# Output-projection prefetch moved earlier, with mask loading and interleave amounts retuned

A Trainium2 kernel in Tile, reviewed for correctness before it was run.

## The reference

~~~python
import math
import jax, jax.numpy as jnp
from jax import lax
import numpy as np
D_MODEL = 1024
BATCH = 1
SEQ = 2048
DEPTH = 1
D_INNER = D_MODEL
HEAD_DIM = 64
N_HEADS = D_INNER // HEAD_DIM
N_MIXERS = 2
GRID_W = 64
NA_ROWS = 8
NA_COLS = 16
NA_QBLOCK = 16
NA_KBLOCK = NA_QBLOCK + NA_COLS
DIL_PAIRS = ((128, 1), (512, 4), (2048, 16))
N_DIL_GROUPS = len(DIL_PAIRS)
RMS_EPS = 1e-6
NEG_INF = -1e30
kernel_name = "hybrid_natten_dilated_encoder"
def rmsnorm(x, g):
    xf = x.astype(jnp.float32)
    y = xf * lax.rsqrt(jnp.mean(xf * xf, axis=-1, keepdims=True) + RMS_EPS)
    return (y * g.astype(jnp.float32)).astype(x.dtype)
def alibi_slopes(n_heads):
    return jnp.asarray(2.0 ** (-8.0 * (np.arange(n_heads) + 1) / n_heads), dtype=jnp.float32)
def neighbourhood_attention(q, k, v, rpb):
    B, S, H, hd = q.shape
    rows = S // GRID_W
    kh = min(NA_ROWS, rows)
    kw = NA_COLS
    nb = GRID_W // NA_QBLOCK
    scale = 1.0 / math.sqrt(hd)
    qg = q.reshape(B, rows, GRID_W, H, hd)
    kg = k.reshape(B, rows, GRID_W, H, hd)
    vg = v.reshape(B, rows, GRID_W, H, hd)
    blk = np.arange(nb)
    kb_start = np.clip(blk * NA_QBLOCK - kw // 2, 0, GRID_W - NA_KBLOCK)
    col_idx = kb_start[:, None] + np.arange(NA_KBLOCK)[None, :]
    q_col = blk[:, None] * NA_QBLOCK + np.arange(NA_QBLOCK)[None, :]
    q_cstart = np.clip(q_col - kw // 2, 0, GRID_W - kw)
    kcol = col_idx[:, None, :]
    col_valid = (kcol >= q_cstart[:, :, None]) & (kcol < q_cstart[:, :, None] + kw)
    col_off = np.clip(kcol - q_col[:, :, None] + NA_COLS - 1, 0, 2 * NA_COLS - 2)
    col_bias = rpb.astype(jnp.float32)[:, :, col_off]
    col_valid = jnp.asarray(col_valid)[:, :, None, :]
    def row_fn(r):
        rs = jnp.clip(r - kh // 2, 0, rows - kh)
        qr = lax.dynamic_index_in_dim(qg, r, axis=1, keepdims=False).reshape(B, nb, NA_QBLOCK, H, hd)
        kr = lax.dynamic_slice_in_dim(kg, rs, kh, axis=1)[:, :, col_idx]
        vr = lax.dynamic_slice_in_dim(vg, rs, kh, axis=1)[:, :, col_idx]
        s = jnp.einsum('bnqhd,bknjhd->bhnqkj', qr, kr).astype(jnp.float32) * scale
        row_off = rs + jnp.arange(kh) - r + NA_ROWS - 1
        bias = jnp.take(col_bias, row_off, axis=1).transpose(0, 2, 3, 1, 4)
        s = jnp.where(col_valid[None, None], s + bias[None], NEG_INF)
        p = jax.nn.softmax(s.reshape(B, H, nb, NA_QBLOCK, kh * NA_KBLOCK), axis=-1)
        p = p.reshape(B, H, nb, NA_QBLOCK, kh, NA_KBLOCK).astype(v.dtype)
        o = jnp.einsum('bhnqkj,bknjhd->bnqhd', p, vr)
        return o.reshape(B, GRID_W, H, hd)
    out = lax.map(row_fn, jnp.arange(rows))
    return out.transpose(1, 0, 2, 3, 4).reshape(B, S, H, hd)
def dilated_attention(q, k, v, dil, radius, slopes):
    B, S, H, hd = q.shape
    L = S // dil
    C = radius
    nc = -(-L // C)
    lp = nc * C
    scale = 1.0 / math.sqrt(hd)
    qs = jnp.pad(q.reshape(B, L, dil, H, hd), ((0, 0), (0, lp - L), (0, 0), (0, 0), (0, 0)))
    qc = qs.reshape(B, nc, C, dil, H, hd)
    def band(a):
        a = jnp.pad(a.reshape(B, L, dil, H, hd), ((0, 0), (C, lp - L + C), (0, 0), (0, 0), (0, 0)))
        a = a.reshape(B, nc + 2, C, dil, H, hd)
        return jnp.concatenate([a[:, :-2], a[:, 1:-1], a[:, 2:]], axis=2)
    kc, vc = band(k), band(v)
    s = jnp.einsum('bncrhd,bnjrhd->bhrncj', qc, kc).astype(jnp.float32) * scale
    q_i = np.arange(nc)[:, None] * C + np.arange(C)[None, :]
    k_i = (np.arange(nc)[:, None] - 1) * C + np.arange(3 * C)[None, :]
    delta = k_i[:, None, :] - q_i[:, :, None]
    valid = jnp.asarray((np.abs(delta) <= radius) & (k_i[:, None, :] >= 0) & (k_i[:, None, :] < L))
    dist = jnp.asarray(np.abs(delta) * dil, dtype=jnp.float32)
    bias = -slopes[:, None, None, None] * dist[None]
    s = jnp.where(valid[None, None, None], s + bias[None, :, None], NEG_INF)
    lse = jax.nn.logsumexp(s, axis=-1)
    p = jnp.exp(s - lse[..., None]).astype(v.dtype)
    o = jnp.einsum('bhrncj,bnjrhd->bncrhd', p, vc)
    o = o.reshape(B, lp, dil, H, hd)[:, :L].reshape(B, S, H, hd)
    lse = lse.transpose(0, 3, 4, 2, 1).reshape(B, lp, dil, H)[:, :L].reshape(B, S, H)
    return o, lse
def neighbourhood_mixer(h, w_in, rpb):
    B, S, _ = h.shape
    proj = h @ w_in
    q, k, v, gate = jnp.split(proj, 4, axis=-1)
    heads = lambda a: a.reshape(B, S, N_HEADS, HEAD_DIM)
    o = neighbourhood_attention(heads(q), heads(k), heads(v), rpb)
    return o.reshape(B, S, D_INNER), gate
def dilated_mixer(h, w_in):
    B, S, _ = h.shape
    proj = h @ w_in
    qkv = proj[..., :3 * N_DIL_GROUPS * D_INNER].reshape(B, S, N_DIL_GROUPS, 3, N_HEADS, HEAD_DIM)
    gate = proj[..., 3 * N_DIL_GROUPS * D_INNER:]
    slopes = alibi_slopes(N_HEADS)
    outs, lses = [], []
    for g, (window, dil) in enumerate(DIL_PAIRS):
        o_g, lse_g = dilated_attention(qkv[:, :, g, 0], qkv[:, :, g, 1], qkv[:, :, g, 2],
                                       dil, window // (2 * dil), slopes)
        outs.append(o_g)
        lses.append(lse_g)
    wts = jax.nn.softmax(jnp.stack(lses, axis=0), axis=0)
    o = jnp.einsum('gbsh,gbshd->bshd', wts, jnp.stack(outs, axis=0).astype(jnp.float32))
    return o.astype(h.dtype).reshape(B, S, D_INNER), gate
def setup_inputs(seed: int = 0) -> dict:
    key = jax.random.key(seed)
    ks = jax.random.split(key, 10)
    f32 = jnp.float32
    n_in_a = 4 * D_INNER
    n_in_b = (3 * N_DIL_GROUPS + 1) * D_INNER
    return {
        "x": jax.random.normal(ks[0], (BATCH, SEQ, D_MODEL), f32),
        "norm_0": 1.0 + 0.02 * jax.random.normal(ks[1], (D_MODEL,), f32),
        "w_in_0": jax.random.normal(ks[2], (D_MODEL, n_in_a), f32) * D_MODEL ** -0.5,
        "rpb_0": 0.02 * jax.random.normal(ks[3], (N_HEADS, 2 * NA_ROWS - 1, 2 * NA_COLS - 1), f32),
        "w_out_0": jax.random.normal(ks[4], (D_INNER, D_MODEL), f32) * D_INNER ** -0.5,
        "norm_1": 1.0 + 0.02 * jax.random.normal(ks[5], (D_MODEL,), f32),
        "w_in_1": jax.random.normal(ks[6], (D_MODEL, n_in_b), f32) * D_MODEL ** -0.5,
        "w_out_1": jax.random.normal(ks[7], (D_INNER, D_MODEL), f32) * D_INNER ** -0.5,
        "norm_f": 1.0 + 0.02 * jax.random.normal(ks[8], (D_MODEL,), f32),
    }
def reference(x, norm_0, w_in_0, rpb_0, w_out_0, norm_1, w_in_1, w_out_1, norm_f):
    layers = ((norm_0, w_in_0, rpb_0, w_out_0), (norm_1, w_in_1, None, w_out_1))
    for i in range(DEPTH):
        g, w_in, rpb, w_out = layers[i]
        h = rmsnorm(x, g)
        if i % N_MIXERS == 0:
            o, gate = neighbourhood_mixer(h, w_in, rpb)
        else:
            o, gate = dilated_mixer(h, w_in)
        x = x + (o * jax.nn.silu(gate)) @ w_out
    return rmsnorm(x, norm_f)
_drawn_inputs = setup_inputs
def setup_inputs(seed=0):
    import zlib
    import numpy as np
    out = dict(_drawn_inputs(seed))
    spreads = {}
    factors = {'norm_0': 8.0, 'rpb_0': 24.106, 'norm_f': 8.985}
    for name, (base, spread) in spreads.items():
        noise = np.random.default_rng([zlib.crc32(name.encode()), seed]).standard_normal(out[name].shape)
        drawn = base * np.exp(spread * noise) if base else spread * noise
        out[name] = __import__('jax').numpy.asarray(drawn.astype(out[name].dtype))
    for name, factor in factors.items():
        out[name] = (out[name] * factor).astype(out[name].dtype)
    return out
~~~

## The kernel before

This version passed the check below.

~~~python
from contextlib import ExitStack
import numpy as np
import concourse.bass as bass
import concourse.tile as tile
from concourse import mybir
from concourse._compat import with_exitstack
from concourse.masks import make_identity
F32 = mybir.dt.float32
F32R = mybir.dt.float32r
BF16 = mybir.dt.bfloat16
I32 = mybir.dt.int32
AF = mybir.ActivationFunctionType
OP = mybir.AluOpType
PSUM = bass.MemoryType.PSUM
DRAM = bass.MemoryType.DRAM
S, D, H, HD = 2048, 1024, 16, 64
ROWS, GW, KH, KW = 32, 64, 8, 16
NK = D // 128
NU = 4 * D // 256
NP = H // 2
RPB_ROWS, RPB_W = 26, 32
EPS = 1e-6
NEG = -1e30
KEY_ROWS = [(0, 11), (4, 19), (12, 27), (20, 32)]
KEY_COLS = [(0, 24), (8, 40), (24, 56), (40, 64)]
ROW_TYPE = [0, 1, 1, 2]
COL_TYPE = [0, 1, 1, 2]
TYPE_ROWS = [(0, 11), (-4, 11), (-4, 8)]
TYPE_COLS = [(0, 24), (-8, 24), (-8, 16)]
MASK_N = [[(u1 - u0) * (v1 - v0) for v0, v1 in TYPE_COLS] for u0, u1 in TYPE_ROWS]
MASK_ALL = sum(sum(n) for n in MASK_N)
KINDS = {"q": 0, "k": 4, "v": 8, "g": 12}
def mask_table():
    out = []
    for t, (u0, u1) in enumerate(TYPE_ROWS):
        T = (0, 1, 3)[t]
        for c, (v0, v1) in enumerate(TYPE_COLS):
            C = (0, 1, 3)[c]
            qr = T * 8 + np.arange(8)[:, None, None, None]
            qc = C * 16 + np.arange(16)[None, :, None, None]
            kr = T * 8 + np.arange(u0, u1)[None, None, :, None]
            kc = C * 16 + np.arange(v0, v1)[None, None, None, :]
            rs = np.clip(qr - KH // 2, 0, ROWS - KH)
            cs = np.clip(qc - KW // 2, 0, GW - KW)
            ok = (kr >= rs) & (kr < rs + KH) & (kc >= cs) & (kc < cs + KW)
            out.append(np.where(ok, 0.0, NEG).astype(np.float32).reshape(128, -1))
    return np.concatenate(out, axis=1)
def blocks(T):
    r0, r1 = KEY_ROWS[T]
    out = []
    for g in range(r0 // 4, (r1 + 3) // 4):
        halves = [h for h in range(2) if abs(2 * T + h - g) <= 1]
        out.append((g, 4 * g - r0, min(4, r1 - 4 * g), halves[0] * 64, len(halves) * 64))
    return out
@with_exitstack
def build(ctx, tc, x, xt, wg, rpb, w_out, n0, nf, masks, out):
    nc = tc.nc
    ctx.enter_context(tc.manual_schedule())
    dram = ctx.enter_context(tc.tile_pool(name="dram", bufs=1, space=DRAM))
    q_hi = [dram.tile([128, S], F32, name=f"q_hi{p}") for p in range(NP)]
    q_lo = [dram.tile([128, S], F32, name=f"q_lo{p}") for p in range(NP)]
    k_hi = [dram.tile([128, S], F32, name=f"k_hi{p}") for p in range(NP)]
    k_lo = [dram.tile([128, S], F32, name=f"k_lo{p}") for p in range(NP)]
    sgd = [dram.tile([128, S], F32, name=f"sgd{p}") for p in range(NP)]
    vd = [dram.tile([2, 4, GW, 8, 128], F32, name=f"vd{u}") for u in range(4)]
    ogd = [dram.tile([128, NP, 512], F32, name=f"ogd{T}") for T in range(4)]
    def pool(name, bufs):
        p = ctx.enter_context(tc.tile_pool(name=name, bufs=bufs))
        return lambda shape, dt, nm: p.tile(shape, dt, name=nm, tag=name)
    one = ctx.enter_context(tc.tile_pool(name="one", bufs=1))
    xs = pool("xs", 32)
    wp = pool("wp", 8)
    raw = pool("raw", 6)
    kp = pool("kp", 4)
    qp = pool("qp", 4)
    vp = pool("vp", 6)
    sp = pool("sp", 2)
    xp = pool("xp", 4)
    pa = pool("pa", 2)
    mp = pool("mp", 8)
    ep = pool("ep", 4)
    ev = pool("ev", 8)
    rbp = pool("rbp", 4)
    dgp = pool("dgp", 1)
    tiny = ctx.enter_context(tc.tile_pool(name="tiny", bufs=6))
    banks = ctx.enter_context(tc.tile_pool(name="banks", bufs=8, space=PSUM))
    def bank(n, name):
        return banks.tile([128, n], F32, name=name, tag="bank")
    ident = one.tile([128, 128], F32, name="ident")
    make_identity(nc, ident)
    ones = one.tile([128, 128], F32, name="ones")
    nc.vector.memset(ones, 1.0)
    mk = one.tile([128, MASK_ALL], BF16, name="mk")
    rt = one.tile([128, 16], F32, name="rt")
    g0 = one.tile([128, NK], F32, name="g0")
    acc = one.tile([128, 512], F32, name="acc")
    nc.sync.dma_start(g0, n0)
    def rsqrt(y, m, n):
        h = tiny.tile([128, 8], I32, name="h")[:, :n]
        a = tiny.tile([128, 8], F32, name="a")[:, :n]
        nc.vector.tensor_scalar(h, m.bitcast(I32), 1, None, op0=OP.arith_shift_right)
        nc.vector.tensor_scalar(y.bitcast(I32), h, -1, 0x5F3759DF, op0=OP.mult, op1=OP.add)
        for _ in range(3):
            nc.vector.tensor_tensor(a, y, y, OP.mult)
            nc.vector.scalar_tensor_tensor(a, a, -0.5, m, op0=OP.mult, op1=OP.mult)
            nc.vector.scalar_tensor_tensor(y, a, 1.5, y, op0=OP.add, op1=OP.mult)
    def load_masks():
        nc.sync.dma_start(mk, masks)
    hh, hl = {}, {}
    rb = {}
    raws, wh, wl = {}, {}, {}
    woh, wol = {}, {}
    def load_item(it):
        kind, a, b = it
        if kind in "tr":
            return
        t = raw([128, 512], F32, "raw")
        raws[it] = t
        if kind in "xs":
            nc.sync.dma_start(t, xt[a * 128:(a + 1) * 128, b * 512:(b + 1) * 512])
        elif kind == "w":
            u = a[0]
            nc.sync.dma_start(t.rearrange("p (k c) -> p k c", c=256), wg[u, :, 2 * b:2 * b + 2, :])
        else:
            nc.sync.dma_start(t, w_out[a * 128:(a + 1) * 128, b * 512:(b + 1) * 512])
    def square(k, t, c):
        if k == 0:
            nc.scalar.activation(acc, t, AF.Square)
        else:
            sq = ev([128, 512], F32, "sq")
            nc.scalar.activation(sq, t, AF.Square)
            (nc.vector if k % 2 or c == 0 else nc.gpsimd).tensor_tensor(acc, acc, sq, OP.add)
    def use_item(it):
        kind, a, b = it
        if kind == "t":
            return stats(b)
        if kind == "r":
            return spread_rstd(b)
        t = raws.pop(it)
        if kind == "x":
            h, l = xs([128, 512], F32R, "hh"), xs([128, 512], F32R, "hl")
            hh[a, b], hl[a, b] = h, l
            nc.scalar.activation(h, t, AF.Copy, scale=g0[:, a:a + 1])
            nc.vector.scalar_tensor_tensor(l, t, g0[:, a:a + 1], h.bitcast(F32), op0=OP.mult, op1=OP.subtract)
            if b < 2:
                square(a, t, b)
        elif kind == "s":
            square(a, t, b)
        elif kind == "w":
            if b % 2 == 0:
                wh[a, b // 2] = wp([128, 4, 256], F32R, "wh")
                wl[a, b // 2] = wp([128, 4, 256], F32R, "wl")
            t = t.rearrange("p (k c) -> p k c", c=256)
            s = slice(b % 2 * 2, b % 2 * 2 + 2)
            h, l = wh[a, b // 2], wl[a, b // 2]
            nc.scalar.activation(h[:, s], t, AF.Copy)
            (nc.gpsimd if b % 2 and state["half"] > 0 else nc.vector).tensor_tensor(l[:, s], t, h[:, s].bitcast(F32), OP.subtract)
        else:
            h, l = xs([128, 512], F32R, "woh"), xs([128, 512], F32R, "wol")
            woh[a, b], wol[a, b] = h, l
            nc.scalar.activation(h, t, AF.Copy)
            (nc.gpsimd if b else nc.vector).tensor_tensor(l, t, h.bitcast(F32), OP.subtract)
    dgs = {}
    def stats(c):
        p = bank(16, "prt")
        for i in range(4):
            nc.tensor.matmul(p[:, i:i + 1], acc[:, i * 128:(i + 1) * 128], ones[:, :1], start=True, stop=True)
        m = tiny.tile([128, 8], F32, name="m")[:, :4]
        nc.vector.tensor_scalar(m, p[:, :4], 1.0 / D, EPS, op0=OP.mult, op1=OP.add)
        rsqrt(rt[:, 4 * c:4 * c + 4], m, 4)
        dg = dgs[c] = dgp([128, 512], F32, "dg")
        for i in range(4):
            nc.vector.tensor_scalar(dg[:, i * 128:(i + 1) * 128], ident, rt[:, 4 * c + i:4 * c + i + 1], None,
                                    op0=OP.mult)
    def spread_rstd(c):
        p = bank(512, "prb")
        nc.tensor.matmul(p, ones, dgs.pop(c), start=True, stop=True)
        rb[c] = rbp([128, 512], F32, "rb")
        nc.scalar.activation(rb[c], p, AF.Copy)
    halves = []
    for ph in range(2):
        cs = (2 * ph, 2 * ph + 1)
        for j in range(4):
            first, last = j == 0, j == 3
            us = [(k, j) for k in "kqvg"]
            groups = [us[:2], us[2:3], us[3:]] if first else ([us[:1], us[1:2], us[2:]] if last else [[u] for u in us])
            for g in groups:
                for c in cs:
                    halves += [(k, j, ph, c) for k, j in g]
    last_use = {}
    for n, (k, j, ph, c) in enumerate(halves):
        last_use["w", (KINDS[k] + j, ph)] = n
        last_use["x", c] = n
    end = len(halves)
    extra = {("q", 1, 1): [("s", b, 2) for b in range(NK)],
             ("v", 1, 1): [("t", 0, 2)],
             ("g", 1, 1): [("r", 0, 2)],
             ("k", 2, 1): [("s", b, 3) for b in range(NK)],
             ("q", 2, 1): [("t", 0, 3)],
             ("v", 2, 1): [("r", 0, 3)]}
    items, seen = [], set()
    for n, (k, j, ph, c) in enumerate(halves):
        a = (KINDS[k] + j, ph)
        wi = [("w", a, b) for b in range(4)] if a not in seen else []
        xi = [("x", b, c) for b in range(NK)] if c not in seen else []
        seen |= {a, c}
        if n == 0:
            for b in range(4):
                items += [wi[b], xi[2 * b], xi[2 * b + 1]]
        else:
            items += [("t", 0, 0)] if c == 1 and xi else []
            items += xi + wi if ph else wi + xi
            if n == 4:
                items += [("t", 0, 1)]
        if ph == 0 and (k, j, c) in extra:
            items += extra[k, j, c]
    items += [("o", a, b) for b in range(2) for a in range(NK)]
    AHEAD = 5
    state = dict(used=0, loaded=0, half=-1, done_halves=0)
    def may_use(it):
        kind, a, b = it
        d = state["done_halves"]
        if kind == "w":
            live = {i[1] for i in items[:state["used"]] if i[0] == "w" and last_use["w", i[1]] >= d}
            return a in live or len(live) < 2
        if kind == "x":
            return sum(last_use["x", i] >= d for i in {i[2] for i in items[:state["used"]] if i[0] == "x"} - {b}) < 2
        if kind == "o":
            return last_use["x", 2 + b] < d
        return True
    def load_ahead():
        while state["loaded"] < min(len(items), state["used"] + AHEAD):
            load_item(items[state["loaded"]])
            state["loaded"] += 1
    def consume(n):
        for _ in range(n):
            load_ahead()
            if state["used"] == len(items) or not may_use(items[state["used"]]):
                return
            it = items[state["used"]]
            state["used"] += 1
            use_item(it)
    def need(it):
        while it in items[state["used"]:]:
            before = state["used"]
            consume(1)
            assert state["used"] > before, (it, items[state["used"]])
    def tiled(t):
        return t.rearrange("p (r C c) -> p C r c", r=8, c=16)
    def blocked(t):
        return t.rearrange("p (C r c) -> p C r c", r=8, c=16)
    pending = []
    clock = [0.0]
    later = []
    def store(key, lag, f):
        n = len(later)
        while n and later[n - 1][0] > clock[0] + lag:
            n -= 1
        later.insert(n, (clock[0] + lag, key, f))
    def due(n):
        clock[0] += n
        while later and later[0][0] <= clock[0]:
            later.pop(0)[2]()
    written = set()
    def must(*keys):
        assert all(k in written for k in keys), keys
        for n in range(len(later) - 1, -1, -1):
            if later[n][1] in keys:
                for _ in range(n + 1):
                    later.pop(0)[2]()
                break
    def flush(c):
        if c not in rb:
            spread_rstd(c)
        while pending:
            pending.pop(0)()
    def evac(kind, hp, c, p):
        while sum(e[1][0] in "kqg" for e in later) > 1:
            later.pop(0)[2]()
        s = slice(c * 512, c * 512 + 512)
        tmp = ev([128, 512], F32, "tmp")
        if kind == "k":
            nc.vector.tensor_tensor(tmp, p, rb[c], OP.mult)
        else:
            nc.vector.tensor_tensor(blocked(tmp), tiled(p), tiled(rb[c]), OP.mult)
        if kind == "g":
            sg = ev([128, 512], F32, "sg")
            nc.scalar.activation(sg, tmp, AF.Tanh, scale=0.5)
            nc.vector.scalar_tensor_tensor(sg, sg, 1.0, tmp, op0=OP.add, op1=OP.mult)
            written.add(("g", hp, c))
            store(("g", hp, c), 12, lambda: nc.sync.dma_start(sgd[hp][:, s], sg))
            return
        hi = ev([128, 512], F32R, "hi")
        lo = ev([128, 512], F32R, "lo")
        if kind == "q":
            nc.scalar.activation(hi, tmp, AF.Copy, scale=HD ** -0.5)
            nc.vector.scalar_tensor_tensor(lo, tmp, HD ** -0.5, hi.bitcast(F32), op0=OP.mult, op1=OP.subtract)
        else:
            nc.scalar.activation(hi, tmp, AF.Copy)
            nc.gpsimd.tensor_tensor(lo, tmp, hi.bitcast(F32), OP.subtract)
        dh, dl = (q_hi, q_lo) if kind == "q" else (k_hi, k_lo)
        written.add((kind, hp, c))
        store((kind, hp, c), 12, lambda: (nc.sync.dma_start(dh[hp][:, s], hi.bitcast(F32)),
                                          nc.sync.dma_start(dl[hp][:, s], lo.bitcast(F32))))
    def group(w, a, c):
        p = bank(512, "pp")
        cols = slice(a * 128, a * 128 + 128)
        for k in range(NK):
            if k in (3, 6):
                consume(1)
            nc.tensor.matmul(p, wh[w, k // 4][:, k % 4, cols], hh[k, c], start=(k == 0), stop=False)
            yield 1
            nc.tensor.matmul(p, wh[w, k // 4][:, k % 4, cols], hl[k, c], start=False, stop=False)
            yield 1
            nc.tensor.matmul(p, wl[w, k // 4][:, k % 4, cols], hh[k, c], start=False, stop=(k == NK - 1))
            yield 1
        return p
    def group_v(w, t):
        c, o = divmod(t, 4)
        o = slice(o * 128, o * 128 + 128)
        p = bank(256, "pv")
        for k in range(NK):
            h, l = wh[w, k // 4][:, k % 4], wl[w, k // 4][:, k % 4]
            nc.tensor.matmul(p, hh[k, c][:, o], h, start=(k == 0), stop=False)
            yield 0.53
            nc.tensor.matmul(p, hh[k, c][:, o], l, start=False, stop=False)
            yield 0.53
            nc.tensor.matmul(p, hl[k, c][:, o], h, start=False, stop=(k == NK - 1))
            yield 0.53
        v = ev([128, 256], F32, "v")
        nc.scalar.activation(v, p, AF.Copy, scale=rt[:, t:t + 1])
        dst = vd[w[0] - 8].rearrange("h r c g d -> g (r c) h d")[t // 2, t % 2 * 128:t % 2 * 128 + 128]
        written.add(("v", w[0] - 8, t))
        store(("v", w[0] - 8, t), 8, lambda: nc.sync.dma_start(dst, v.rearrange("p (h d) -> p h d", h=2)))
    def first_groups(w):
        ps = [bank(512, "pp") for _ in range(2)]
        for k in range(NK):
            need(("x", k, 0))
            need(("w", w, k // 2))
            for a, p in enumerate(ps):
                cols = slice(a * 128, a * 128 + 128)
                h, l = wh[w, k // 4][:, k % 4, cols], wl[w, k // 4][:, k % 4, cols]
                nc.tensor.matmul(p, h, hh[k, 0], start=(k == 0), stop=False)
                nc.tensor.matmul(p, h, hl[k, 0], start=False, stop=False)
                nc.tensor.matmul(p, l, hh[k, 0], start=False, stop=(k == NK - 1))
        return ps
    def projections():
        for n, (kind, j, ph, c) in enumerate(halves):
            state["half"] = n
            w = (KINDS[kind] + j, ph)
            if n == 0:
                for a, p in enumerate(first_groups(w)):
                    pending.append(lambda a=a, p=p: evac("k", a, 0, p))
                yield 1
            elif kind == "v":
                for i in range(4):
                    consume(2)
                    for b in range(4):
                        need(("w", w, b))
                    yield from group_v(w, 4 * c + i)
            else:
                for a in range(2):
                    if n == len(halves) - 1:
                        load_og(0) if a == 0 else split_og(0)
                    consume(2 if n < 4 else 1)
                    for b in range(4):
                        need(("w", w, b))
                    for k in range(NK):
                        need(("x", k, c))
                    p = yield from group(w, a, c)
                    pending.append(lambda kind=kind, hp=2 * j + a, c=c, p=p: evac(kind, hp, c, p))
                    if n == 1 and not a:
                        need(("t", 0, 0))
                    if n == 3 and not a:
                        need(("t", 0, 1))
                    if n > 3 or n and a and n != 2:
                        flush(c)
            state["done_halves"] = n + 1
    KT, VT, QT, EM, SG, E = {}, {}, {}, {}, {}, {}
    OG = {}
    order = [(p, 0) for p in range(NP)]
    order += [(p, T) for p in range(6) for T in (1, 2, 3)]
    order += [(p, T) for T in (1, 2, 3) for p in (6, 7)]
    pairs = [(p, T, (h, h + 1)) for p, T in order for h in (0, 2)]
    N = len(pairs)
    def width(C):
        return KEY_COLS[C][1] - KEY_COLS[C][0]
    def load_qk(p, T):
        r0, r1 = KEY_ROWS[T]
        n = (r1 - r0) * GW
        must(*[("k", p, c) for c in range(r0 // 8, (r1 + 7) // 8)], ("q", p, T))
        KT[p, T] = []
        for src in (k_hi, k_lo):
            t = kp([128, 960], F32R, "kt")
            KT[p, T].append(t.rearrange("p (r c) -> p r c", c=GW))
            nc.sync.dma_start(t[:, :n].bitcast(F32), src[p][:, r0 * GW:r1 * GW])
        QT[p, T] = []
        for src in (q_hi, q_lo):
            t = qp([128, 512], F32R, "qt")
            QT[p, T].append(t)
            nc.sync.dma_start(t.bitcast(F32), src[p][:, T * 512:T * 512 + 512])
    def load_v(p, T, C):
        r0, r1 = KEY_ROWS[T]
        g0_, g1_ = r0 // 4, (r1 + 3) // 4
        c0, c1 = KEY_COLS[C]
        must(*[("v", p // 2, t) for t in range(r0 // 2, 2 * g1_)])
        t = vp([128, 4, 128], F32, "vt")
        VT[p, T, C] = t
        src = vd[p // 2][p % 2].rearrange("r c g d -> r c (g d)")
        nc.sync.dma_start(t[:4 * (c1 - c0), :g1_ - g0_].rearrange("p g d -> p (g d)"),
                          src[:, c0:c1, g0_ * 128:g1_ * 128])
    def load_sg(p, T):
        must(("g", p, T))
        SG[p, T] = sp([128, 512], F32, "sgt")
        nc.sync.dma_start(SG[p, T], sgd[p][:, T * 512:T * 512 + 512])
    def load_e(p):
        for s in range(2):
            t = ep([128, 480], F32, "e")
            E[p, s] = t.rearrange("p (u v) -> p u v", v=32)
            nc.sync.dma_start(t, rpb[2 * p + s])
    def bias(p, ty, cty):
        m0 = sum(sum(n) for n in MASK_N[:ty]) + sum(MASK_N[ty][:cty])
        (u0, u1), (v0, v1) = TYPE_ROWS[ty], TYPE_COLS[cty]
        n = MASK_N[ty][cty]
        sh = lambda a: a.rearrange("p (u v) -> p u v", v=v1 - v0)
        for s in range(2):
            t = mp([128, 480], F32, "em")[:, :n]
            EM[p, ty, cty, s] = t
            (nc.vector if s else nc.gpsimd).tensor_tensor(
                sh(t), E[p, s][:, u0 + 4:u1 + 4, v0 + 8:v1 + 8], sh(mk[:, m0:m0 + n]), OP.add)
    X, PT, O, ST = {}, {}, {}, {}
    def scores(i):
        p, T, cs = pairs[i]
        kh, kl = KT[p, T]
        qh, ql = QT[p, T]
        r0, r1 = KEY_ROWS[T]
        got = []
        for C in cs:
            c0, c1 = KEY_COLS[C]
            qs = slice(C * 128, C * 128 + 128)
            pst = [bank((r1 - r0) * (c1 - c0), f"s{s}") for s in range(2)]
            for m, (qq, kk) in enumerate(((qh, kh), (qh, kl), (ql, kh))):
                for s in range(2):
                    a = slice(s * 64, s * 64 + 64)
                    nc.tensor.matmul(pst[s], qq[a, qs], kk[a, :r1 - r0, c0:c1], start=(m == 0), stop=(m == 2))
            got.append((C, pst))
        for C, pst in got:
            n = (r1 - r0) * width(C)
            ST[i, C] = st = tiny.tile([128, 6], F32, name="st")
            X[i, C] = [xp([128, 480], F32, f"x{s}")[:, :n] for s in range(2)]
            for s in range(2):
                nc.vector.tensor_tensor_reduce(X[i, C][s], pst[s], EM[p, ROW_TYPE[T], COL_TYPE[C], s], -1.0, 1e38,
                                               OP.add, OP.min, st[:, s:s + 1])
            for s in range(2):
                nc.scalar.activation(X[i, C][s], X[i, C][s], AF.Exp, bias=st[:, s:s + 1], scale=-1.0,
                                     accum_out=st[:, 2 + s:3 + s])
    def normalise(i):
        for C in pairs[i][2]:
            st = ST.pop((i, C))
            nc.vector.reciprocal(st[:, 4:6], st[:, 2:4])
            for s in range(2):
                nc.gpsimd.tensor_scalar(X[i, C][s], X[i, C][s], st[:, 4 + s:5 + s], 0.5, op0=OP.mult, op1=OP.mult)
    def turn(dst, i, C, s, blk, q0, nq):
        g, lr, nr = blk[:3]
        w = width(C)
        nc.tensor.transpose(dst[:nr * w], X[i, C][s][q0:q0 + nq, lr * w:(lr + nr) * w],
                            ident[q0:q0 + nq, q0:q0 + nq])
    def split(T):
        bl = blocks(T)
        return [b for b in bl if b[4] == 128], [b for b in bl if b[4] == 64]
    def turns(i):
        p, T, cs = pairs[i]
        full, part = split(T)
        halves_ = [full + [b for b in part if b[3] == 64 * h] for h in range(2)]
        for C in cs:
            t = PT[i, C] = pa([128, 768], F32, "pta")
            slots = t.rearrange("p (n h q) -> p h n q", h=2, q=64)
            ph = [bank(384, f"ph{h}") for h in range(2)]
            for j in range(3):
                for s in range(2):
                    for h in range(2):
                        if j < len(halves_[h]):
                            o = j * 128 + s * 64
                            turn(ph[h][:, o:o + 64], i, C, s, halves_[h][j], 64 * h, 64)
            for h in range(2):
                four = sum(b[2] == 4 for b in halves_[h])
                k = 4 * width(C)
                put = (lambda o, i_: nc.scalar.activation(o, i_, AF.Copy)) if h else nc.vector.tensor_copy
                put(slots[:k, h, :2 * four], ph[h][:k, :128 * four].rearrange("p (n q) -> p n q", q=64))
                if four < len(halves_[h]):
                    k = halves_[h][four][2] * width(C)
                    put(slots[:k, h, 2 * four:2 * four + 2],
                        ph[h][:k, 128 * four:128 * four + 128].rearrange("p (n q) -> p n q", q=64))
    def values(i):
        p, T, cs = pairs[i]
        full, part = split(T)
        if cs[0] == 0:
            O[p, T] = bank(512, "o")
        o = O[p, T]
        g0_ = KEY_ROWS[T][0] // 4
        vt = {C: VT.pop((p, T, C)) for C in cs}
        for C in cs:
            X.pop((i, C))
        def product(C, s, blk, t, at, first, last):
            g, lr, nr, q0, nq = blk
            k = nr * width(C)
            nc.tensor.matmul(o[s * 64:s * 64 + 64, C * 128 + q0:C * 128 + q0 + nq],
                             vt[C][:k, g - g0_, s * 64:s * 64 + 64], t[:k, at:at + nq],
                             start=first, stop=last, skip_group_check=True)
        for C in cs:
            for b, blk in enumerate(full):
                for s in range(2):
                    product(C, s, blk, PT[i, C], b * 256 + s * 128, b == 0, False)
            for h, blk in enumerate(part):
                for s in range(2):
                    product(C, s, blk, PT[i, C], 512 + s * 128 + blk[3], False, h == len(part) - 1)
            del PT[i, C]
        if cs[1] == 3:
            og = ev([128, 512], F32, "og")
            nc.vector.tensor_tensor(og, o, SG.pop((p, T)), OP.mult)
            written.add(("og", p, T))
            store(("og", p, T), 8, lambda: nc.sync.dma_start(ogd[T][:, p], og))
    late = {}
    def late_loads():
        nfb = [ev([128, 512], F32, "nfb") for _ in range(2)]
        for j in range(2):
            nc.sync.dma_start(nfb[j], bass.AP(tensor=nf.tensor, offset=nf.offset + 512 * j,
                                              ap=[[0, 128], [1, 512]]))
        late["nf"] = nfb
    RES, G = {}, {}
    tiles = S // 128
    def og_ready(n):
        return n < tiles and all(("og", p, n // 4) in written for p in range(NP))
    def load_og(n):
        T, i = divmod(n, 4)
        must(*[("og", p, T) for p in range(NP)])
        G[n] = t = wp([128, NK, 128], F32, "ograw")
        nc.sync.dma_start(t, ogd[T][:, :, i * 128:i * 128 + 128])
    def load_res(n):
        RES[n] = [raw([128, 512], F32, "xr") for _ in range(2)]
        for j in range(2):
            nc.sync.dma_start(RES[n][j], x[n * 128:n * 128 + 128, 512 * j:512 * j + 512])
    def split_og(n):
        t = G[n]
        h, l = wp([128, NK, 128], F32R, "gh"), wp([128, NK, 128], F32R, "gl")
        for j in range(2):
            s = slice(4 * j, 4 * j + 4)
            nc.scalar.activation(h[:, s], t[:, s], AF.Copy)
            nc.vector.tensor_tensor(l[:, s], t[:, s], h[:, s].bitcast(F32), OP.subtract)
        G[n] = (h, l)
    def finish(n, ps):
        xr = RES.pop(n)
        y = [ev([128, 512], F32, "y") for _ in range(2)]
        st = tiny.tile([128, 8], F32, name="st3")
        for j in range(2):
            nc.vector.tensor_tensor(y[j], ps[j], xr[j], OP.add)
            nc.scalar.activation(xr[j], y[j], AF.Square, accum_out=st[:, j:j + 1])
        def root():
            nc.vector.tensor_tensor(st[:, 2:3], st[:, 0:1], st[:, 1:2], OP.add)
            nc.vector.tensor_scalar(st[:, 3:4], st[:, 2:3], 1.0 / D, EPS, op0=OP.mult, op1=OP.add)
            rsqrt(st[:, 4:5], st[:, 3:4], 1)
        def scale():
            nc.vector.scalar_tensor_tensor(y[0], y[0], st[:, 4:5], late["nf"][0], op0=OP.mult, op1=OP.mult)
            nc.scalar.activation(y[1], y[1], AF.Copy, scale=st[:, 4:5])
            nc.gpsimd.tensor_tensor(y[1], y[1], late["nf"][1], OP.mult)
        def send():
            for j in range(2):
                nc.sync.dma_start(out[n * 128:n * 128 + 128, 512 * j:512 * j + 512], y[j])
        store(("y", n), 8, root)
        store(("y", n), 12, scale)
        store(("y", n), 26, send)
    def outputs():
        ready = dict(loaded=1, split=1)
        def ahead(n):
            while ready["loaded"] <= min(n + 2, tiles - 1) and og_ready(ready["loaded"]):
                load_og(ready["loaded"])
                load_res(ready["loaded"])
                ready["loaded"] += 1
        for n in range(tiles):
            while n >= ready["loaded"]:
                ahead(n)
                if n >= ready["loaded"]:
                    yield None
            while n >= ready["split"]:
                split_og(ready["split"])
                ready["split"] += 1
            ahead(n)
            gh, gl = G.pop(n)
            ps = []
            for j in range(2):
                p = bank(512, "po")
                ps.append(p)
                for k in range(NK):
                    while (k, j) not in woh:
                        consume(1)
                    if n < 2 and k % 2 == 0:
                        consume(1)
                    nc.tensor.matmul(p, gh[:, k], woh[k, j], start=(k == 0), stop=False)
                    yield 1
                    nc.tensor.matmul(p, gl[:, k], woh[k, j], start=False, stop=False)
                    yield 1
                    nc.tensor.matmul(p, gh[:, k], wol[k, j], start=False, stop=(k == NK - 1))
                    yield 1
                if j == 0 and ready["split"] == n + 1 and n + 1 < ready["loaded"]:
                    split_og(n + 1)
                    ready["split"] += 1
                    if n == 0:
                        load_res(0)
                        late_loads()
            finish(n, ps)
    z = ev([128, 512], BF16, "z")
    nc.gpsimd.memset(z, 0.0)
    zp = bank(512, "zp")
    for _ in range(10):
        nc.tensor.matmul(zp, z[:, :128], z, start=True, stop=True)
    weight = {k: 96 if k != "v" else 24 * 8 * 0.53 for k in "kqvg"}
    quad = sum(weight.values())
    amount = [quad / 4] * 16 + [quad / 12] * 36 + [34.0] * 6 + [46.0] * (N + 1 - 58)
    fill = projections()
    outs = outputs()
    credit = [0.0]
    alive = [True]
    def feed(n):
        credit[0] += n
        while credit[0] > 0:
            if alive[0]:
                got = next(fill, None)
                if got is None:
                    alive[0] = False
                    continue
            else:
                got = next(outs, None)
                if got is None:
                    due(credit[0])
                    credit[0] = 0.0
                    return
            credit[0] -= got
            due(got)
    feed(1)
    load_masks()
    while state["half"] < 8:
        feed(12)
    def prepare(i):
        p, T, cs = pairs[i]
        m = i // 2
        nx = order[m + 1] if m + 1 < len(order) else None
        ty = ROW_TYPE[T]
        if cs[0] == 0:
            for key in [key for key in EM if key[:2] != (p, ty)]:
                del EM[key]
            bias(p, ty, 2) if (p, ty, 2, 0) not in EM else None
            for C in cs:
                load_v(p, T, C)
            if nx:
                load_qk(*nx)
                if nx[0] != p:
                    load_e(nx[0])
        else:
            for C in cs:
                load_v(p, T, C)
            load_sg(p, T)
            if nx and (nx[0], ROW_TYPE[nx[1]]) != (p, ty):
                for s in range(2):
                    del EM[p, ty, 0, s]
                for cty in (0, 1):
                    bias(nx[0], ROW_TYPE[nx[1]], cty)
    load_e(0)
    load_qk(0, 0)
    for cty in (0, 1):
        bias(0, 0, cty)
    for i in range(N + 1):
        a = amount[i]
        feed(a * 0.45)
        if i:
            normalise(i - 1)
        if i < N:
            prepare(i)
        feed(a * 0.55)
        if i:
            turns(i - 1)
        if i < N:
            scores(i)
        if i:
            values(i - 1)
    while next(outs, 0) != 0:
        due(1)
    due(1e9)
def kernel(**inputs):
    import concourse.bacc as _bacc
    import ml_dtypes
    from concourse.bass_utils import run_bass_kernel_spmd as _run
    x = np.asarray(inputs["x"]).reshape(S, D)
    xp = x.reshape(4, 8, 4, 16, D).transpose(0, 2, 1, 3, 4).reshape(S, D)
    pad = np.zeros((H, RPB_ROWS, RPB_W), np.asarray(inputs["rpb_0"]).dtype)
    pad[:, 6:6 + 2 * KH - 1, :2 * KW - 1] = np.asarray(inputs["rpb_0"])
    pad = pad.reshape(H, -1)
    spread = np.stack([pad[:, (9 - r) * RPB_W + 7 - c:][:, :480] for r in range(8) for c in range(16)], axis=1)
    arrays = {
        "x": np.ascontiguousarray(xp),
        "xt": np.ascontiguousarray(x.T),
        "wg": np.ascontiguousarray(np.asarray(inputs["w_in_0"]).reshape(NK, 128, NU, 256).transpose(2, 1, 0, 3)),
        "rpb": np.ascontiguousarray(spread),
        "w_out": np.ascontiguousarray(np.asarray(inputs["w_out_0"])),
        "n0": np.ascontiguousarray(np.asarray(inputs["norm_0"]).reshape(NK, 128).T),
        "nf": np.ascontiguousarray(np.asarray(inputs["norm_f"])),
        "masks": mask_table().astype(ml_dtypes.bfloat16),
    }
    nc = _bacc.Bacc("TRN2", target_bir_lowering=False, num_devices=1, dynamic_dma_scratch_size=2048)
    args = [nc.dram_tensor(f"in_{n}_dram", a.shape, mybir.dt.from_np(a.dtype), kind="ExternalInput").ap()
            for n, a in arrays.items()]
    args.append(nc.dram_tensor("out_0_dram", (S, D), F32, kind="ExternalOutput").ap())
    with tile.TileContext(nc) as tc:
        build(tc, *args)
    r = _run(nc, [{f"in_{n}_dram": a for n, a in arrays.items()}], core_ids=[0])
    y = r.results[0]["out_0_dram"].reshape(4, 4, 8, 16, D).transpose(0, 2, 1, 3, 4)
    return np.ascontiguousarray(y).reshape(1, S, D)
~~~

## The change

The change aims to shorten the hand-over from the input projections to the output projection and the tail behind it. The final-norm weights and the first residual tile are fetched during the last projection half, attention outputs are stored sooner, and a shared `ahead` also runs after each attention pair to prefetch later output tiles. The mask load is issued at half 4 to keep it clear of the start-up loads. The per-pair work amounts are adjusted to match.

~~~diff
--- before.py
+++ after.py
@@ -360,9 +360,14 @@
                     yield from group_v(w, 4 * c + i)
             else:
                 for a in range(2):
                     if n == len(halves) - 1:
-                        load_og(0) if a == 0 else split_og(0)
+                        if a == 0:
+                            load_og(0)
+                            late_loads()
+                        else:
+                            split_og(0)
+                            load_res(0)
                     consume(2 if n < 4 else 1)
                     for b in range(4):
                         need(("w", w, b))
                     for k in range(NK):
@@ -518,9 +523,9 @@
         if cs[1] == 3:
             og = ev([128, 512], F32, "og")
             nc.vector.tensor_tensor(og, o, SG.pop((p, T)), OP.mult)
             written.add(("og", p, T))
-            store(("og", p, T), 8, lambda: nc.sync.dma_start(ogd[T][:, p], og))
+            store(("og", p, T), 3, lambda: nc.sync.dma_start(ogd[T][:, p], og))
     late = {}
     def late_loads():
         nfb = [ev([128, 512], F32, "nfb") for _ in range(2)]
         for j in range(2):
@@ -568,16 +573,17 @@
                 nc.sync.dma_start(out[n * 128:n * 128 + 128, 512 * j:512 * j + 512], y[j])
         store(("y", n), 8, root)
         store(("y", n), 12, scale)
         store(("y", n), 26, send)
+    ready = dict(loaded=1, split=1, now=0)
+    def ahead(n):
+        while ready["loaded"] <= min(n + 2, tiles - 1) and og_ready(ready["loaded"]):
+            load_og(ready["loaded"])
+            load_res(ready["loaded"])
+            ready["loaded"] += 1
     def outputs():
-        ready = dict(loaded=1, split=1)
-        def ahead(n):
-            while ready["loaded"] <= min(n + 2, tiles - 1) and og_ready(ready["loaded"]):
-                load_og(ready["loaded"])
-                load_res(ready["loaded"])
-                ready["loaded"] += 1
         for n in range(tiles):
+            ready["now"] = n
             while n >= ready["loaded"]:
                 ahead(n)
                 if n >= ready["loaded"]:
                     yield None
@@ -603,20 +609,17 @@
                     yield 1
                 if j == 0 and ready["split"] == n + 1 and n + 1 < ready["loaded"]:
                     split_og(n + 1)
                     ready["split"] += 1
-                    if n == 0:
-                        load_res(0)
-                        late_loads()
             finish(n, ps)
     z = ev([128, 512], BF16, "z")
     nc.gpsimd.memset(z, 0.0)
     zp = bank(512, "zp")
     for _ in range(10):
         nc.tensor.matmul(zp, z[:, :128], z, start=True, stop=True)
     weight = {k: 96 if k != "v" else 24 * 8 * 0.53 for k in "kqvg"}
     quad = sum(weight.values())
-    amount = [quad / 4] * 16 + [quad / 12] * 36 + [34.0] * 6 + [46.0] * (N + 1 - 58)
+    amount = [quad / 4] * 16 + [quad / 12] * 36 + [31.0] * 5 + [47.0] * (N + 1 - 57)
     fill = projections()
     outs = outputs()
     credit = [0.0]
     alive = [True]
@@ -636,8 +639,10 @@
                     return
             credit[0] -= got
             due(got)
     feed(1)
+    while state["half"] < 4:
+        feed(12)
     load_masks()
     while state["half"] < 8:
         feed(12)
     def prepare(i):
@@ -681,8 +686,10 @@
         if i < N:
             scores(i)
         if i:
             values(i - 1)
+        if not alive[0]:
+            ahead(ready["now"])
     while next(outs, 0) != 0:
         due(1)
     due(1e9)
 def kernel(**inputs):
~~~

## The check

The check is the build for the chip, then a run in the instruction-level simulator with its race detector on. The run must end, and the outputs must be finite and agree with the reference within bounds. The ways it can end:

A. it passes
B. a data race: two accesses to the same memory (SBUF, PSUM or DRAM) that nothing orders, a PSUM bank conflict among them
C. a semaphore race: a wait that different increments can meet, or an increment or clear that is not ordered with a wait and can change what the wait sees
D. deadlock or hang: instructions wait on each other for ever, whether the build finds the cycle, the simulator stops, or the run times out
E. NaN or inf turns up in an output or on the way
F. wrong values: finite, but they differ from the reference by more than the check allows
G. a read of memory that was never written or still holds another tile's data, or an access out of bounds
H. the build refuses the kernel: no space, an operand or instruction that the hardware rules do not allow, or a check of the builder such as low-precision accumulation
I. the chip stops the program with an error

## The review, before the run

**`raw` pool, the place that deserves the least trust.** `raw = pool("raw", 6)` serves two clients. One is the weight stager: `AHEAD = 5`, one tile per `("o", a, b)` item, released once `use_item` has split it. The other is `load_res`, which takes two tiles per output row block and holds them until `finish(n, ps)`.

State at the last halves:
- The final halves are n=61 `(g, c=2)`, n=62 `(v, c=3)` and n=63 `(g, c=3)`.
- `("o", a, 0)` becomes usable once half 61 is done. The four `consume(2)` calls in half 62 use exactly those eight items.
- In half 63, `consume(1)` calls `load_ahead`, which brings the loaded count to used + 5. Items o0..o4 of b=1 then sit in `raw`.
- None of them may be used, because `last_use["x", 2 + b] < d` reads 63 < 63 until the half ends. Five slots are taken.

First-write order of `raw` tiles after the change:
1. o0..o4, five tiles.
2. `load_res(0)` at half 63, a=1: two tiles. The first takes slot six and the second waits for o0.
3. `outputs()` starts. `ahead(0)` runs `load_res(1)` and `load_res(2)`, four tiles. `og_ready(1)` and `og_ready(2)` depend only on T=0, which was finished after pair 15.
4. o5, o6 and o7, requested by the `consume(1)` calls at k=2, 4 and 6 of j=0.

Uses o0..o3 fall at j=0, k=0, 2, 4, 6, and o4 at j=1, k=0. These free five slots, and the waiting residual tiles take all five. All six slots then hold res0, res1 and res2.

The DMA for o5 needs a seventh slot. The earliest release is res0 in `finish(0, ps)`, which runs only after both j loops. The j=1 loop needs `woh[5, 1]`, which comes from o5. The cycle is o5 → slot of res0 → `finish(0)` → matmul with `woh[5, 1]` → o5. Tiles of one tag are first written in code order, so o5 cannot overtake the residuals. Every later load on the sync queue also sits behind it.

**Same count before the change.** The order was o0..o4, res1, res2, o5, o6, o7, res0. Then o5 waits for o3, o6 for o4, o7 for o5, and res0 for o6 and o7. Every release precedes `finish(0)`, so the old position of `load_res(0)` after j=0 was what kept it live. Neither `AHEAD` nor the pool size changed to compensate.

**When it happens.** The pre-loop overshoots half 8 by 7 units. Projections therefore end about 6 units before the end of pair 51's feeds, and the o5 use falls in pair 52. Retuning `amount` does not alter the tile order.

**Other areas checked:**
- `ev`: `late_loads` now pins two of eight slots earlier. At that point the last `v` and perhaps one `og` await their stores, so the two loads find slots. Six remain for the last evacuations.
- `wp`: `load_og(0)` and `split_og(0)` keep their places. Steady state is gh/gl for n and n+1 plus two raw blocks, which is six of eight.
- `ahead(ready["now"])` from the main loop keeps the same n+2 limit, so steady state is three residual pairs, exactly six slots. That is safe only with no `o` item outstanding.
- `load_masks()` after half 4 still precedes the first `bias`, and the tile dependency orders the two.
- The `og` store lag of 3 only moves the store. `load_og` still calls `must` on all eight keys, so the DRAM read follows the writes.
- `late["nf"]` is set before any `scale()` closure runs.
- PSUM use, start/stop flags, arithmetic, shapes and layouts are untouched.

Chances: A 5%, B 1%, C 0.5%, D 90%, E 0.5%, F 1%, G 0.5%, H 1%, I 0.5%.

Forecast: D

## The result

The version deadlocked.

~~~text
DeadlockException: Deadlock detected!
Tile raw_11336 (needed by I-11337, InstDMACopy from kernel.py::125) is waiting for a slot of tag 'raw' (without tag= or offset=, a tile's tag is its name) of pool 'raw' (bufs=6); all of that tag's slots are held by xr_11257, xr_11258, xr_11315, xr_11316, xr_11321, xr_11322.
If the tiles on a line above must be live at the same time, raise bufs= for their tag or give some of them another tag.
  line 719, in kernel: with tile.TileContext(nc) as tc:
~~~

## Why

**The lines at fault.** `load_res(0)` now sits in half 63, beside `split_og(0)`. Before, it stood in `outputs()` after the j=0 loop of tile 0. The pool `raw = pool("raw", 6)` and `AHEAD = 5` are unchanged.

**What the message names.** Counting lines, kernel.py 125 is the `w_out` load at the end of `load_item`, so the waiter is an `("o", a, b)` item. All six holders are `xr` tiles, which only `load_res` creates: three pairs, for output tiles 0, 1 and 2.

**Code order of the `raw` tiles.** Call the items `("o", 0, 1)` to `("o", 7, 1)` o0 to o7.
1. By a=1 of half 63, o0 to o4 are loaded (o4 by the `consume(1)` at a=0). None may be used, because `last_use["x", 2 + b] < d` reads 63 < 63.
2. `load_res(0)` at a=1 creates two tiles.
3. `ahead(0)`, at the start of `outputs()`, creates the pairs for tiles 1 and 2.
4. o5 is loaded at j=0, k=2, when `consume(1)` finds one item used and tops the lead up to five.
5. The Copy that reads o5 comes at j=1, k=2.
6. `finish(0, ps)`, the last user of pair 0, follows the j=1 loop.

The tile numbers agree. Between `xr_11322` and `raw_11336` lie two residual DMAs, one bank, two tiles and two instructions for splitting o0, and six matmuls for k=0 and k=1. That is thirteen numbers, 11323 to 11335, and it makes the waiter o5.

**Who waits for whom.** o0 to o4 and the first residual tile fill the six slots. The other five residual tiles take the slots of o0 to o4 as these are split; those splits run on ScalarE and GpSimd and need no later load. o5 comes after all six residuals in code and finds no slot.

The first slot to come free is one of pair 0, in `finish(0, ps)`. The second tile of that pair needs `ps[1]`, hence `woh[5, 1]`, hence o5. The first needs only `ps[0]`, but its last user is the ScalarE Square, which stands after o5's ScalarE Copy in code. Either way the release waits for o5 and o5 waits for the release.

**Why the earlier version passed.** Its order was o0 to o4, pairs 1 and 2, o5, o6, o7, pair 0. o5 took o3's slot, o6 took o4's, o7 took o5's, and pair 0 took those of o6 and o7. All these releases come before `finish(0, ps)`.

**Repair.** None is shown. The smallest supported one, not run, puts `if n == 0: load_res(0)` back after `split_og(n + 1)` and drops the call in half 63. This restores the `raw` order of the version that passed and so removes the cycle. `late_loads()` can stay moved as far as `raw` is concerned, since it uses `ev`. By the same count seven slots would also do (o5 would take o4's slot), but whether memory has room is not shown, and that is not run either.

**Not involved.** The `og` store lag, the position of `load_masks()` and the amounts do not change the order of `raw` tiles. Hoisting `ready` and `ahead` does not either. The added `ahead(ready["now"])` is not what loaded pairs 1 and 2: in the number count their loads are followed directly by tile 0's bank, the split of o0 and the first matmuls.

**Not settled.** The build stopped here, so the earlier `late_loads()`, the new lag and the results remain unchecked. That ScalarE keeps code order for the first tile of pair 0 is inferred from `manual_schedule()` and from the message listing that tile as held.

## On a chip

The build stops at the deadlock, so no program reaches a chip. If the same waits were emitted, the o5 load and `finish(0, ps)` would wait on each other for ever and the kernel would hang; the Trainium skill's "Debugging Trainium Hangs" lists an unsatisfiable set of dependencies or semaphore waits among the causes of hangs. The wait cycle rests on the code and the tool message, not on a chip run.

## The review in hindsight

The review was right in letter and cause. The deciding step was the first-write order of `raw` tiles with the slots counted: "All six slots then hold res0, res1 and res2." The message lists exactly three `xr` pairs, with a `w_out` load as the waiter. Running the same count on the version before showed that the old place of `load_res(0)` was what kept it live.

One link was looser than stated. The review closes the cycle through the "matmul with `woh[5, 1]`". That holds for the second tile of pair 0 only. The first is read with `ps[0]`, which needs no b=1 weight. It stays held because its last user, `nc.scalar.activation(xr[j], y[j], AF.Square, ...)`, comes after o5's `nc.scalar.activation(h, t, AF.Copy)` in code on the same engine. Reading `finish` per j would have shown this.

The remark that the o5 use falls in pair 52 agrees with a count of the units in `amount` and the projections; the tool message does not show it, and nothing in the argument needs it.

## What to carry to other kernels

When a prefetch is moved earlier, list every tile of its tag in the order of first write, old and new, and walk the slots through both lists. Look for a short-lived staging tile that now comes after long-lived ones filling the pool, when the holders' last use needs that staging tile. Check the release of each holder both by its data and by what stands before it on the same engine. A pool shared by a run-ahead loader and by tiles held to the end of a step needs this count even if its size is unchanged.
